# Two-layer conditioned backbone with feed-forward, windowed attention and short-convolution blocks

A Trainium2 kernel in Tile, and a series of changes to it. Each change is traced through the code, then its result is given.

The kernel runs two layers of feed-forward, attention and short-convolution sub-blocks on 256 rows of width 1024, each modulated by vectors computed from a condition. Every large matmul is three F32R products of hi and lo halves, made by `split` (inline for `oT`) on ScalarE and VectorE and accumulated in PSUM banks tagged `mm` and `at`; transposes use `tp`. Weights stream through `wr`, `wh` and `wl` as two-chunk units, while activations share 38 `act` slots. PE is listed in `tc.manual_schedule`, so its work keeps code order, and generators interleave attention steps, projection fillers, a background modulation stream and `Late` closures that `tick` fires. Tile orders the other engines by data dependencies and by slots, which a tile takes at its first write.

## The inputs

The reference program's inputs, by name, type and shape:

~~~text
x: float32 [1, 256, 1024]
c: float32 [1, 1024]
ctx: float32 [1, 256, 1024]
c_ctx: float32 [1024]
ada_w: float32 [2, 1024, 9216]
ada_b: float32 [2, 9216]
ln_g: float32 [2, 3, 1024]
ln_b: float32 [2, 3, 1024]
ffn_w_in: float32 [2, 2, 1024, 5632]
ffn_w_out: float32 [2, 2, 2816, 1024]
na_w_qkv: float32 [1, 1024, 3072]
na_w_out: float32 [1, 1024, 1024]
na_rpb: float32 [1, 16, 15, 31]
sc_w_in: float32 [1, 1024, 3072]
sc_conv: float32 [1, 3, 1024]
sc_w_out: float32 [1, 1024, 1024]
~~~

## The kernel

This version passes the check below.

~~~python
from contextlib import ExitStack
from itertools import islice
import concourse.bass as bass
import concourse.tile as tile
from concourse import mybir
from concourse.masks import make_identity
from concourse._compat import with_exitstack
F32 = mybir.dt.float32
F32R = mybir.dt.float32r
AF = mybir.ActivationFunctionType
ALU = mybir.AluOpType
AX = mybir.AxisListType
PSUM = bass.MemoryType.PSUM
P = 128
D = 1024
FF = 2816
KC = D // P
NH = 16
HD = 64
ALPHA = float((2.0 * 2) ** 0.25)
EPS = 1e-6
NP = FF // 256
UK = 2
KU = KC // UK
UN = UK * 512
NACT = 38
S2 = 7
WB = (4, 6, 6)
PB = {"mm": 3, "at": 3, "tp": 2}
W_EARLY = 60
ADA_LATE = 100
LN_EARLY = 60
LEAD = 6
XAT = 1
LN_LAG = 5
G_LAG = 3
@with_exitstack
def backbone_kernel(
    ctx: ExitStack,
    tc: tile.TileContext,
    x, c, ctxt, c_ctx, ada_w, ada_b, ln_g, ln_b,
    ffn_w_in, ffn_w_out, na_w_qkv, na_w_out, na_rpb_rev,
    sc_w_in, sc_conv, sc_w_out, rope_tab, win_mask, out,
):
    nc = tc.nc
    sync = nc.sync
    cp = ctx.enter_context(tc.tile_pool(name="cp", bufs=1))
    wp = ctx.enter_context(tc.tile_pool(name="wp", bufs=3))
    ap = ctx.enter_context(tc.tile_pool(name="ap", bufs=NACT))
    sp = ctx.enter_context(tc.tile_pool(name="sp", bufs=2))
    pp = ctx.enter_context(tc.tile_pool(name="pp", bufs=4, space=PSUM))
    ctx.enter_context(tc.manual_schedule(engines={mybir.EngineType.PE}))
    phase = tc.tile_pool(name="ph0", bufs=1)
    hp = phase.__enter__()
    uid = [0]
    w_early = [0]
    ext = [0, 0]
    ada_late = [0]
    def nm(s):
        uid[0] += 1
        return f"{s}_{uid[0]}"
    def act(dt=F32, s="a"):
        return ap.tile([P, 512], dt, tag="act", name=nm(s))
    def bank(tag, s):
        return pp.tile([P, 512], F32, tag=tag, bufs=PB[tag], name=nm(s))
    def mmb(s="mm", t=0):
        return bank("at" if t % 2 else "mm", s)
    def tpb(s="tp"):
        return bank("tp", s)
    def split(src, hi, lo):
        nc.scalar.activation(hi, src, AF.Copy)
        nc.vector.tensor_tensor(out=lo, in0=src, in1=hi.bitcast(F32), op=ALU.subtract)
    clock = [0]
    waiting = []
    background = [None, 0.0, 0.0]
    class Late:
        def __init__(self, n, fn):
            self.due, self.fn, self.val, self.done = clock[0] + n, fn, None, False
            waiting.append(self)
        def get(self):
            if not self.done:
                self.done = True
                waiting.remove(self)
                self.val = self.fn()
            return self.val
    def settle():
        while waiting:
            waiting[0].get()
    def bg_step():
        with tc.high_priority(offset=-ada_late[0]):
            if next(background[0], 0) == 0:
                background[0] = None
    def tick(n=1):
        clock[0] += n
        for w in [w for w in waiting if w.due <= clock[0]]:
            w.get()
        background[2] += background[1] * n
        while background[0] is not None and background[2] >= 1:
            background[2] -= 1
            bg_step()
    def set_background(gen, rate):
        background[:] = [gen, rate, 0.0]
    def drain():
        while background[0] is not None:
            bg_step()
    def mmu(ps, ops, first, last):
        n = len(ops)
        for i, (lh, ll, rh, rl) in enumerate(ops):
            nc.tensor.matmul(ps, lh, rh, start=first and i == 0, stop=False)
            nc.tensor.matmul(ps, lh, rl, start=False, stop=False)
        for i, (lh, ll, rh, rl) in enumerate(ops):
            nc.tensor.matmul(ps, ll, rh, start=False, stop=last and i == n - 1)
    def wunit(srcs, kn, s):
        raw = wp.tile([P, UN], F32, tag="wr", bufs=WB[0], name=nm(s + "r"))
        ext[1] += 1
        if ext[0] and ext[1] % 4 == 0:
            hi = hp.tile([P, UN], F32R, tag="whx", bufs=2, name=nm(s + "h"))
            lo = hp.tile([P, UN], F32R, tag="wlx", bufs=2, name=nm(s + "l"))
        else:
            hi = wp.tile([P, UN], F32R, tag="wh", bufs=WB[1], name=nm(s + "h"))
            lo = wp.tile([P, UN], F32R, tag="wl", bufs=WB[2], name=nm(s + "l"))
        rv, hv, lv = (t[:, :kn * 512].rearrange("p (a b) -> p a b", a=kn) for t in (raw, hi, lo))
        with tc.high_priority(offset=w_early[0]):
            for src, c in srcs:
                sync.dma_start(rv[:, :, c:c + src.shape[2]], src)
            split(raw[:, :kn * 512], hi[:, :kn * 512], lo[:, :kn * 512])
        return hv, lv
    def wrows(w, r0, n, c0, s):
        src = w[r0:r0 + n * P, c0:c0 + 512].rearrange("(k p) n -> p k n", p=P)
        return wunit([(src, 0)], n, s)
    def wpair(w, u, c0, c1, s):
        if c1 == c0 + 256:
            return wrows(w, u * UK * P, UK, c0, s)
        src = w[u * UK * P:(u + 1) * UK * P, :].rearrange("(k p) n -> p k n", p=P)
        return wunit([(src[:, :, c0:c0 + 256], 0), (src[:, :, c1:c1 + 256], 256)], UK, s)
    ident = cp.tile([P, P], F32, tag="ident", name="ident")
    make_identity(nc, ident)
    lnc = cp.tile([P, 2], F32, tag="lnc", name="lnc")
    nc.gpsimd.memset(lnc[:, 0:1], EPS)
    nc.gpsimd.memset(lnc[:, 1:2], -0.5)
    cst = cp.tile([P, KC, 32], F32, tag="cst", name="cst")
    nc.vector.memset(cst, 0.0)
    warm = cp.tile([1, 1], F32, tag="warm", name="warm")
    nc.gpsimd.memset(warm, 0.0)
    nc.scalar.activation(warm, warm, AF.Silu)
    crow = cp.tile([16, P], F32, tag="crow", name="crow")
    sync.dma_start(crow[0:8], c[0].rearrange("(a b) -> a b", b=P))
    sync.dma_start(crow[8:16], c_ctx.rearrange("(a b) -> a b", b=P))
    pt = tpb("ctp")
    nc.tensor.transpose(pt[:, 0:16], crow, ident[0:16, 0:16])
    nc.scalar.activation(cst[:, :, 0:2], pt[:, 0:16].rearrange("p (v k) -> p k v", v=2), AF.Silu)
    ones = cp.tile([P, 32], F32, tag="ones", name="ones")
    nc.vector.memset(ones, 1.0)
    sel = cp.tile([P, 4], F32, tag="sel", name="sel")
    idv = ident.rearrange("p (o m e) -> p o m e", o=2, m=2)
    nc.vector.tensor_tensor(out=sel.rearrange("p (m v) -> p m v", m=2), in0=idv[:, 0, :, 0:2],
                            in1=idv[:, 1, :, 0:2], op=ALU.add)
    win_sb = cp.tile([P, 64], F32, tag="wmask", name="wmask")
    rope = cp.tile([P, 2, 4, HD], F32, tag="rope", name="rope")
    scr = [tc.dram_tile([2, 9 * D], F32, name=f"scr{i}") for i in range(2)]
    bscr = tc.dram_tile([NH, 64, 7, 64], F32, name="bscr")
    def ada(vecs):
        acc = {}
        for l, m in dict.fromkeys((l, m) for l, m, _ in vecs):
            for k in range(KC):
                w = hp.tile([P, D], F32, tag="ar", bufs=3, name=nm("ar"))
                sync.dma_start(w, ada_w[l, k * P:(k + 1) * P, m * D:(m + 1) * D])
                for i, vec in enumerate(vecs):
                    if vec[:2] != (l, m):
                        continue
                    if k == 0:
                        acc[i] = [hp.tile([P, 512], F32, tag="acc", bufs=4, name=nm("acc")) for _ in range(2)]
                    sc = cst[:, k, vec[2]:vec[2] + 1]
                    for h in range(2):
                        src, a = w[:, h * 512:(h + 1) * 512], acc[i][h]
                        if k == 0:
                            nc.vector.tensor_scalar(a, src, sc, None, op0=ALU.mult)
                        else:
                            nc.vector.scalar_tensor_tensor(out=a, in0=src, scalar=sc, in1=a,
                                                           op0=ALU.mult, op1=ALU.add)
                yield 1
        n = 2 * len(vecs)
        bt = hp.tile([P, 512], F32, tag="adab", name=nm("adab"))
        for i, (l, m, v) in enumerate(vecs):
            sync.dma_start(bt[64 * i:64 * i + 64],
                           bass.AP(ada_b.tensor, ada_b.offset + (l * 9 + m) * D, [[512, 2], [0, 32], [1, 512]]))
        yield 1
        yield 1
        yield 1
        rows = hp.tile([P, 512], F32, tag="adar", name=nm("adar"))
        ps = tpb("ada")
        for i in range(len(vecs)):
            for h in range(2):
                j = 2 * i + h
                nc.tensor.matmul(ps[32 * j:32 * j + 32, :], ones, acc[i][h], start=True, stop=True)
        nc.vector.tensor_tensor(out=rows[:32 * n], in0=ps[:32 * n], in1=bt[:32 * n], op=ALU.add)
        for i, (l, m, v) in enumerate(vecs):
            sync.dma_start(scr[l][v, m * D:(m + 1) * D].rearrange("(a b) -> a b", b=512),
                           rows[64 * i:64 * i + 64:32, :])
        yield 1
    def stream(*groups):
        for g in groups:
            yield from ada(g)
    def row_bc(src, half, s):
        t = act(F32, s)
        sync.dma_start(t, bass.AP(src.tensor, src.offset + half * 512, [[0, P], [1, 512]]))
        return t
    def mod_rows(l, m, s):
        return [row_bc(scr[l][0, m * D:(m + 1) * D], h, s) for h in range(2)]
    def ln_rows(l, i):
        return ([row_bc(ln_g[l, i], h, "lng") for h in range(2)],
                [row_bc(ln_b[l, i], h, "lnb") for h in range(2)])
    def fold_cols(l, v, m, ln):
        r = sp.tile([32, P], F32, tag="mrow", bufs=2, name=nm("mrow"))
        for i, src in enumerate((scr[l][v, (m + 1) * D:(m + 2) * D], scr[l][v, m * D:(m + 1) * D],
                                 ln_g[ln[0], ln[1]], ln_b[ln[0], ln[1]])):
            sync.dma_start(r[8 * i:8 * i + 8], src.rearrange("(a b) -> a b", b=P))
        def rest():
            ps = tpb("mcT")
            nc.tensor.transpose(ps[:, 0:32], r, ident[0:32, 0:32])
            c = sp.tile([P, 6, KC], F32, tag="gcol", bufs=2, name=nm("gcol"))
            nc.vector.tensor_copy(c[:, 0:4].rearrange("p a b -> p (a b)"), ps[:, 0:32])
            nc.vector.scalar_tensor_tensor(out=c[:, 4], in0=c[:, 0], scalar=1.0, in1=c[:, 2], op0=ALU.add, op1=ALU.mult)
            nc.vector.scalar_tensor_tensor(out=c[:, 5], in0=c[:, 0], scalar=1.0, in1=c[:, 3], op0=ALU.add, op1=ALU.mult)
            nc.vector.tensor_tensor(out=c[:, 5], in0=c[:, 5], in1=c[:, 1], op=ALU.add)
            return c[:, 4], c[:, 5]
        return Late(6, rest)
    def residual(ps, xt, gate, wgt, alpha, stats=None):
        t = sp.tile([P, 512], F32, tag="tmp", bufs=3, name=nm("res"))
        nc.vector.scalar_tensor_tensor(out=t, in0=ps, scalar=wgt, in1=gate, op0=ALU.mult, op1=ALU.mult)
        if alpha is None:
            nc.vector.tensor_tensor(out=xt, in0=xt, in1=t, op=ALU.add)
        else:
            nc.vector.scalar_tensor_tensor(out=xt, in0=xt, scalar=alpha, in1=t, op0=ALU.mult, op1=ALU.add)
        if stats is not None:
            nc.vector.bn_stats(stats, xt)
    def stat_tile():
        return sp.tile([P, 2, 6], F32, tag="stats", bufs=6, name=nm("st"))
    def finish_stats(st):
        mv = sp.tile([P, 2], F32, tag="mv", bufs=6, name=nm("mv"))
        nc.vector.bn_aggr(mv, st)
        rs = sp.tile([P, 1], F32, tag="rs", bufs=6, name=nm("rs"))
        nc.gpsimd.tensor_tensor(out=rs, in0=mv[:, 1:2], in1=lnc[:, 0:1], op=ALU.add)
        nc.gpsimd.tensor_tensor(out=rs, in0=rs, in1=lnc[:, 1:2], op=ALU.pow)
        return mv, rs
    def modulated(z, mv, rs, GB, lag):
        for h in range(2):
            nc.vector.tensor_scalar(z[h], z[h], mv[:, 0:1], rs, op0=ALU.subtract, op1=ALU.mult)
        def rest():
            G, B = GB.get()
            res = []
            for h in range(2):
                ps = tpb("hT")
                for k in range(4):
                    nc.tensor.transpose(ps[:, k * P:(k + 1) * P], z[h][:, k * P:(k + 1) * P], ident)
                t = sp.tile([P, 512], F32, tag="s2", bufs=S2, name=nm("h"))
                with tc.high_priority(offset=LN_EARLY):
                    for k in range(4):
                        nc.scalar.activation(t[:, k * P:(k + 1) * P], ps[:, k * P:(k + 1) * P], AF.Identity,
                                             bias=B[:, 4 * h + k:4 * h + k + 1], scale=G[:, 4 * h + k:4 * h + k + 1])
                    hi, lo = act(F32R, "hTh"), act(F32R, "hTl")
                    split(t, hi, lo)
                res.append((hi, lo))
            return res
        return Late(lag, rest)
    def hsl(hT, k):
        hi, lo = hT.get()[k // 4]
        s = (k % 4) * P
        return hi[:, s:s + P], lo[:, s:s + P]
    def lead_in(np):
        r = range(KU)
        o = [(0, 0, u) for u in r] + [(0, 1, u) for u in r[:2]] + [(1, 0, u) for u in r] + [(1, 1, u) for u in r[:2]]
        o += [(t, 1, u) for u in r[2:] for t in range(2)]
        return o + [(t, p, u) for p in range(2, np) for u in r for t in range(2)]
    def panels(cols, w, hTs, order, done, s):
        units, banks = {}, {}
        for t, p, u in order:
            if (p, u) not in units:
                units[p, u] = wpair(w, u, *cols[p], s)
            if (t, p) not in banks:
                banks[t, p] = mmb(s, t)
            hi, lo = units[p, u]
            ops = [(*hsl(hTs[t], UK * u + i), hi[:, i], lo[:, i]) for i in range(UK)]
            mmu(banks[t, p], ops, u == 0, u == KU - 1)
            if u == KU - 1:
                done(p, t, banks.pop((t, p)))
            yield
            tick()
    def run(gen):
        for _ in gen:
            pass
    def gated(func, finish, s):
        part, res = {}, []
        def done(p, t, bk):
            g = sp.tile([P, 256], F32, tag="s2", bufs=S2, name=nm("sil"))
            nc.scalar.activation(g, bk[:, 0:256], func)
            nc.vector.tensor_tensor(out=g, in0=g, in1=bk[:, 256:512], op=ALU.mult)
            part[p, t] = g
            if t == 1:
                def rest():
                    ps = tpb(s)
                    for i in range(2):
                        g = part.pop((p, i))
                        for j in range(2):
                            nc.tensor.transpose(ps[:, j * 256 + i * P:j * 256 + (i + 1) * P], g[:, j * P:(j + 1) * P], ident)
                    return finish(p, ps)
                res.append(Late(G_LAG, rest))
        return done, res
    def order_skew(nu):
        u = [(n, i) for n in range(2) for i in range(nu)]
        o = []
        for i in range(len(u) + LEAD):
            if i < len(u):
                o.append((0, *u[i]))
            if i >= LEAD:
                o.append((1, *u[i - LEAD]))
        return o
    def order_late(nu):
        e = nu - 1
        banks = ((0, 0), (0, 1), (1, 0))
        o = [(t, n, u) for t, n in banks for u in range(e - 1)]
        o += [(t, n, u) for u in (e - 1, e) for t, n in banks]
        return o + [(1, 1, u) for u in range(nu)]
    def out_gemm(w, lhs, nk, order, evac, s, wrow0=0):
        nu = -(-nk // UK)
        units, banks = {}, {}
        for t, n, u in order:
            k0, kn = u * UK, min(UK, nk - u * UK)
            if (n, u) not in units:
                units[n, u] = wrows(w, wrow0 + k0 * P, kn, n * 512, s)
            if (t, n) not in banks:
                banks[t, n] = mmb(s, t)
            hi, lo = units[n, u]
            mmu(banks[t, n], [(*lhs(k0 + i, t), hi[:, i], lo[:, i]) for i in range(kn)], u == 0, u == nu - 1)
            if u == nu - 1:
                with tc.high_priority(offset=LN_EARLY):
                    evac(t, n, banks[t, n])
            yield
            tick()
    w_in, w_out = ffn_w_in[0, 0], ffn_w_out[0, 0]
    ab0 = [hp.tile([P, 512], F32, tag="acc", bufs=4, name=nm("ab0")) for _ in range(2)]
    for h in range(2):
        nc.vector.memset(ab0[h], 0.0)
        sync.dma_start(ab0[h][0:64], bass.AP(ada_b.tensor, ada_b.offset + h * 512, [[D, 2], [0, 32], [1, 512]]))
    xt = []
    for t in range(4):
        if t < 2:
            xt.append([act(F32, "x") for _ in range(2)])
        else:
            big = hp.tile([P, 2, 512], F32, tag="pt", bufs=4, name=nm("xc"))
            xt.append([big[:, 0], big[:, 1]])
    mcol = cp.tile([P, KC, 2, 2], F32, tag="mcol", name="mcol")
    hT0 = []
    def start_quarter(q):
        ps = tpb("ada")
        for k2 in range(KC // 2):
            w = hp.tile([P, D], F32, tag="ar", bufs=3, name=nm("ar")).rearrange("p (k m c) -> p k m c", k=2, m=2)
            for i in range(2):
                k = 2 * k2 + i
                sync.dma_start(w[:, i], bass.AP(ada_w.tensor, ada_w.offset + k * P * 9 * D + q * 256,
                                                [[9 * D, P], [D, 2], [1, 256]]))
            for j in range(4):
                i, m = j // 2, j % 2
                nc.tensor.matmul(ps[32 * j:32 * j + 32, 0:256], cst[:, 2 * k2 + i, :], w[:, i, m, :],
                                 start=(k2 == 0), stop=(k2 == KC // 2 - 1))
            if k2 % 2:
                yield
            if k2 == XAT:
                for t in range(4):
                    src = x[0] if t < 2 else ctxt[0]
                    sync.dma_start(xt[t][q // 2][:, (q % 2) * 256:(q % 2 + 1) * 256],
                                   src[(t % 2) * P:(t % 2 + 1) * P, q * 256:(q + 1) * 256])
        rows = sp.tile([P, 256], F32, tag="s2", bufs=S2, name=nm("rows"))
        nc.vector.tensor_tensor(out=rows, in0=ps[:, 0:256], in1=ab0[q // 2][:, (q % 2) * 256:(q % 2 + 1) * 256], op=ALU.add)
        def xT(k):
            px = tpb("xT")
            for t in range(4):
                nc.tensor.transpose(px[:, t * P:(t + 1) * P], xt[t][k // 4][:, (k % 4) * P:(k % 4 + 1) * P], ident)
            return px
        def mod(k, px):
            t = sp.tile([P, 512], F32, tag="s2", bufs=S2, name=nm("h"))
            for v in range(2):
                nc.vector.tensor_scalar(t[:, v * 256:(v + 1) * 256], px[:, v * 256:(v + 1) * 256],
                                        mcol[:, k, 1, v:v + 1], mcol[:, k, 0, v:v + 1], op0=ALU.mult, op1=ALU.add)
            hi, lo = act(F32R, "h0h"), act(F32R, "h0l")
            split(t, hi, lo)
            hT0.append((hi, lo))
        px = xT(2 * q)
        yield
        pc = tpb("mc")
        for i in range(2):
            nc.tensor.matmul(pc[:, 4 * i:4 * i + 4], rows[:, i * P:(i + 1) * P], sel, start=True, stop=True)
        pv = pc[:, 0:8].rearrange("p (k m v) -> p k m v", k=2, m=2)
        nc.vector.tensor_copy(mcol[:, 2 * q:2 * q + 2, 0, :], pv[:, :, 0, :])
        nc.vector.tensor_scalar(mcol[:, 2 * q:2 * q + 2, 1, :], pv[:, :, 1, :], 1.0, None, op0=ALU.add)
        mod(2 * q, px)
        yield
        mod(2 * q + 1, xT(2 * q + 1))
        yield
    def f0_mm(ps, units, j, z, ks):
        s = slice(z * 256 + j * P, z * 256 + (j + 1) * P)
        for k in ks:
            hi, lo = units[k // UK]
            lh, ll = hi[:, k % UK, s], lo[:, k % UK, s]
            nc.tensor.matmul(ps, lh, hT0[k][0], start=(k == 0), stop=False)
            nc.tensor.matmul(ps, lh, hT0[k][1], start=False, stop=False)
            nc.tensor.matmul(ps, ll, hT0[k][0], start=False, stop=(k == KC - 1))
    def f0_gate(bk):
        t = sp.tile([P, 512], F32, tag="s2", bufs=S2, name=nm("sil0"))
        nc.scalar.activation(t, bk[0], AF.Silu)
        nc.vector.tensor_tensor(out=t, in0=t, in1=bk[1], op=ALU.mult)
        hi, lo = act(F32R, "gh"), act(F32R, "gl")
        split(t, hi, lo)
        return hi, lo
    def w1(p, us=range(KU)):
        return [wpair(w_in, u, p * 256, FF + p * 256, "w1") for u in us]
    def bias_scratch():
        wm = win_sb.unsqueeze(1).to_broadcast([P, 7, 64])
        for h2 in range(NH // 2):
            raw = sp.tile([P, 7, 64], F32, tag="s2", bufs=S2, name=nm("braw"))
            for i in range(2):
                sync.dma_start(raw[64 * i:64 * i + 64],
                               bass.AP(na_rpb_rev.tensor, na_rpb_rev.offset + (2 * h2 + i) * 465 + 4 * 31 - 48,
                                       [[1, 64], [31, 7], [1, 64]]))
            bt = sp.tile([P, 7, 64], F32, tag="s2", bufs=S2, name=nm("bprep"))
            nc.vector.tensor_tensor(out=bt, in0=raw[:, :, ::-1], in1=wm, op=ALU.add)
            sync.dma_start(bscr[2 * h2:2 * h2 + 2].rearrange("h c a b -> (h c) a b"), bt)
    u0, u1 = [], []
    b0 = [[mmb("f0", z) for z in range(2)] for _ in range(2)]
    b1 = [mmb("f0", z) for z in range(2)]
    run(start_quarter(0))
    for q in range(4):
        nxt = start_quarter(q + 1) if q < 3 else iter(())
        u0 += w1(0, [q])
        u1 += w1(1, [q])
        ks = (2 * q, 2 * q + 1)
        for bk, un, j, z in [(b0[j][z], u0, j, z) for j in range(2) for z in range(2)] + [(b1[z], u1, 0, z) for z in range(2)]:
            f0_mm(bk, un, j, z, ks)
            next(nxt, 0)
        run(nxt)
    sync.dma_start(win_sb, win_mask)
    sync.dma_start(rope, rope_tab.rearrange("(t p) a b -> p t a b", p=P))
    w_early[0] = W_EARLY
    set_background(stream([(0, 2, 0), (0, 2, 1)], [(0, 3, 0), (0, 3, 1)], [(0, 4, 0), (0, 4, 1)],
                          [(0, 5, 0), (0, 6, 0)], [(0, 7, 0), (0, 8, 0)], [(1, 0, 0)]), 0.45)
    ada_late[0] = 0
    stats, gates, hTs = {}, [], {}
    GB = None
    parts = ((0, 4), (4, 8), (8, NP))
    for fh, (p0, p1) in enumerate(parts):
        gT = []
        for p in range(p0, p1):
            units = u0 if p == 0 else u1 if p == 1 else w1(p)
            for j in range(2):
                if p == 0:
                    bk = b0[j]
                elif p == 1 and j == 0:
                    bk = b1
                else:
                    bk = []
                    for z in range(2):
                        bk.append(mmb("f0", z))
                        for k in range(0, KC, 2):
                            f0_mm(bk[z], units, j, z, (k, k + 1))
                            tick()
                gT.append(f0_gate(bk))
        if fh == 0:
            bias_scratch()
            for v in range(2):
                big = hp.tile([P, 2, 512], F32, tag="pt", bufs=4, name=nm("gate"))
                sync.dma_start(big.rearrange("p a b -> p (a b)"),
                               bass.AP(scr[0].tensor, scr[0][v, 2 * D:3 * D].offset, [[0, P], [1, D]]))
                gates.append([big[:, 0], big[:, 1]])
            background[1] = 0.4
            ada_late[0] = ADA_LATE
        def evac(t, n, bank, fh=fh):
            if fh < 2:
                residual(bank, xt[t][n], gates[t // 2][n], 0.5, None if fh else ALPHA)
                return
            if n == 0:
                stats[t] = stat_tile()
            residual(bank, xt[t][n], gates[t // 2][n], 0.5, None, stats[t][:, n])
            if n == 1:
                mv, rs = finish_stats(stats[t])
                hTs[t] = modulated(xt[t], mv, rs, GB[t // 2], LN_LAG + (1 if t else 0))
        if fh == 2:
            drain()
            GB = [fold_cols(0, v, 3, (0, 0)) for v in range(2)]
        nk = 2 * (p1 - p0)
        order = [(t, n, u) for n in range(2) for t in range(4) for u in range(nk // UK)]
        run(out_gemm(w_out, lambda k, t: (gT[k][0][:, t * P:(t + 1) * P], gT[k][1][:, t * P:(t + 1) * P]),
                     nk, order, evac, "w2", wrow0=p0 * 256))
    def new_x(l, i):
        lnr = ln_rows(l, i)
        for t in range(2):
            for h in range(2):
                nc.vector.tensor_tensor(out=xt[t][h], in0=xt[t][h], in1=lnr[0][h], op=ALU.mult)
                nc.vector.tensor_tensor(out=xt[t][h], in0=xt[t][h], in1=lnr[1][h], op=ALU.add)
    def sub_end(w, lhs, nk, l, i, gm, wgt, nxt, s, order):
        gate = mod_rows(l, gm, "gate")
        lnr = None if nxt else ln_rows(l, i)
        GB = fold_cols(nxt[0], 0, nxt[1], (l, i)) if nxt else None
        st, hTs = {}, [None, None]
        def evac(t, n, bank):
            if n == 0:
                st[t] = stat_tile()
            residual(bank, xt[t][n], gate[n], wgt, ALPHA, st[t][:, n])
            if n == 1:
                mv, rs = finish_stats(st[t])
                if nxt:
                    hTs[t] = modulated(xt[t], mv, rs, GB, LN_LAG + t)
                else:
                    for h in range(2):
                        nc.vector.scalar_tensor_tensor(out=xt[t][h], in0=xt[t][h], scalar=mv[:, 0:1], in1=lnr[0][h],
                                                       op0=ALU.subtract, op1=ALU.mult)
                    for h in range(2):
                        nc.vector.scalar_tensor_tensor(out=xt[t][h], in0=xt[t][h], scalar=rs, in1=lnr[1][h],
                                                       op0=ALU.mult, op1=ALU.add)
                        sync.dma_start(out[0, t * P:(t + 1) * P, h * 512:(h + 1) * 512], xt[t][h])
        return out_gemm(w, lhs, nk, order, evac, s), hTs, (lambda: new_x(l, i))
    def lhs_T(tl):
        def f(k, t):
            s = (k % 2) * 256 + t * P
            g = tl[k // 2]
            hi, lo = g.get() if isinstance(g, Late) else g
            return hi[:, s:s + P], lo[:, s:s + P]
        return f
    def ffn(hTs, later, l, j, i, gm, nxt):
        def finish(p, ps):
            hi, lo = act(F32R, "gh"), act(F32R, "gl")
            split(ps, hi, lo)
            return hi, lo
        done, gT = gated(AF.Silu, finish, "gT")
        def done2(p, t, bk):
            done(p, t, bk)
            if p == 1 and t == 1:
                later()
        run(panels([(p * 256, FF + p * 256) for p in range(NP)], ffn_w_in[l, j], hTs, lead_in(NP), done2, "w1"))
        drain()
        g, hTs, later = sub_end(ffn_w_out[l, j], lhs_T(gT), 2 * NP, l, i, gm, 0.5, nxt, "w2", order_skew(NP))
        run(g)
        return hTs, later
    def roped(src, t, which, nh):
        n = nh * HD
        C = rope[:, t, 2 * which, :]
        S = rope[:, t, 2 * which + 1, :].rearrange("p (a b e) -> p a b e", a=2, b=2)
        r1 = sp.tile([P, n], F32, tag="s2", bufs=S2, name=nm("r1"))
        r2 = sp.tile([P, n], F32, tag="tmp", bufs=3, name=nm("r2"))
        nc.vector.tensor_tensor(out=r1.rearrange("p (h d) -> p h d", h=nh), in0=src.rearrange("p (h d) -> p h d", h=nh),
                                in1=C.unsqueeze(1).to_broadcast([P, nh, HD]), op=ALU.mult)
        bv = src.rearrange("p (h a b e) -> p h a b e", h=nh, a=2, b=2)
        rv = r2.rearrange("p (h a b e) -> p h a b e", h=nh, a=2, b=2)
        for b in range(2):
            nc.vector.tensor_tensor(out=rv[:, :, :, b, :], in0=bv[:, :, :, 1 - b, :],
                                    in1=S[:, :, b, :].unsqueeze(1).to_broadcast([P, nh, 2, 16]), op=ALU.mult)
        nc.vector.tensor_tensor(out=r1, in0=r1, in1=r2, op=ALU.add)
        return r1
    def bias_tile(h, qt):
        bt = hp.tile([P, 256], F32, tag="bias", bufs=6, name=nm("bias"))
        for i in range(2):
            r = 2 * qt + i
            bias_dma[:] = [sync.dma_start(bt[64 * i:64 * i + 64], bscr[h, :, 3 - r:7 - r, :].rearrange("c a b -> c (a b)"))]
        return bt
    w_qkv = na_w_qkv[0]
    def tile_panel(c0, c1, hl, s, each):
        units = []
        for t, hT in enumerate(hl):
            bk = mmb(s)
            for u in range(KU):
                if t == 0:
                    units.append(wpair(w_qkv, u, c0, c1, s))
                hi, lo = units[u]
                mmu(bk, [(*hsl(hT, UK * u + i), hi[:, i], lo[:, i]) for i in range(UK)], u == 0, u == KU - 1)
                if u == KU - 1:
                    each(t, bk)
                yield
                tick()
    def kv_quarter(g, res):
        krs, v = [], []
        vt = [(act(F32R, "vh"), act(F32R, "vl")) for _ in range(2)]
        def each(t, bk):
            if t < 2:
                krs.append(roped(bk[:, 0:256], t, 1, 4))
            else:
                r1 = sp.tile([P, 256], F32, tag="s2", bufs=S2, name=nm("kc"))
                nc.scalar.activation(r1, bk[:, 0:256], AF.Copy)
                krs.append(r1)
            s = slice((t % 2) * 256, (t % 2) * 256 + 256)
            vh, vl = vt[t // 2]
            split(bk[:, 256:512], vh[:, s], vl[:, s])
            v.append((vh[:, s], vl[:, s]))
        yield from tile_panel(D + g * 256, 2 * D + g * 256, [hTs[t] for t in range(4)], "wkv", each)
        def rest():
            kT = []
            for j in range(2):
                ps = tpb("kT")
                for t in range(4):
                    nc.tensor.transpose(ps[:, t * P:(t + 1) * P], krs[t][:, j * P:(j + 1) * P], ident)
                hi, lo = act(F32R, "kTh"), act(F32R, "kTl")
                split(ps, hi, lo)
                kT.append((hi, lo))
            return kT
        res.append((Late(1, rest), v))
    def q_half(g, res):
        qrs = []
        yield from tile_panel(g * 512, g * 512 + 256, [hTs[0], hTs[1]], "wq", lambda t, bk: qrs.append(roped(bk, t, 0, 8)))
        def rest():
            qT = []
            for j in range(2):
                ps = tpb("qT")
                for i in range(2):
                    for t in range(2):
                        nc.tensor.transpose(ps[:, i * 256 + t * P:i * 256 + (t + 1) * P],
                                            qrs[t][:, (2 * j + i) * P:(2 * j + i + 1) * P], ident)
                hi, lo = act(F32R, "qTh"), act(F32R, "qTl")
                split(ps, hi, lo)
                qT.append((hi, lo))
            return qT
        res.append(Late(2, rest))
    oT = []
    bias_dma = []
    KV, Q = [], []
    def scores(h, qt):
        bt = bias_tile(h, qt)
        S = bank("at", "S")
        hq = h % 8
        p0 = 64 * (h % 2)
        ch = hq // 2
        qh, ql = Q[h // 8].get()[ch // 2]
        qs = slice((ch % 2) * 256 + qt * P, (ch % 2) * 256 + (qt + 1) * P)
        kh, kl = KV[h // 4][0].get()[(h % 4) // 2]
        ps = slice(p0, p0 + 64)
        mmu(S, [(qh[ps, qs], ql[ps, qs], kh[ps, :], kl[ps, :])], True, True)
        nc.vector.tensor_tensor(out=S[:, 0:256], in0=S[:, 0:256], in1=bt, op=ALU.add)
        mx = hp.tile([P, 3], F32, tag="mx", bufs=6, name=nm("mx"))
        nc.vector.tensor_reduce(out=mx[:, 0:1], in_=S, axis=AX.X, op=ALU.max, negate=True)
        pr = hp.tile([P, 512], F32, tag="pr", bufs=3, name=nm("pr"))
        nc.scalar.activation(pr, S, AF.Exp, bias=mx[:, 0:1], accum_out=mx[:, 1:2])
        nc.vector.reciprocal(mx[:, 2:3], mx[:, 1:2])
        nc.scalar.activation(pr, pr, AF.Copy, scale=mx[:, 2:3])
        return pr
    PT = {}
    def probs_T(h, qt, pr):
        if qt == 0:
            PT[h] = [hp.tile([P, 4, 256], F32R, tag="pt", bufs=4, name=nm("pT")) for _ in range(2)]
        pth, ptl = PT[h]
        pt = tpb("PT")
        for k in range(4):
            nc.tensor.transpose(pt[:, k * P:(k + 1) * P], pr[:, k * P:(k + 1) * P], ident)
        split(pt.rearrange("p (k q) -> p k q", k=4), pth[:, :, qt * P:(qt + 1) * P], ptl[:, :, qt * P:(qt + 1) * P])
    def values(h):
        pth, ptl = PT.pop(h)
        p0, hl = 64 * (h % 2), h % 4
        v = KV[h // 4][1]
        o = mmb("o")
        mmu(o[0:64, 0:256], [(*(z[:, hl * 64:(hl + 1) * 64] for z in v[k]), pth[:, k], ptl[:, k]) for k in range(4)], True, True)
        gch = h // 2
        if len(oT) <= gch // 2:
            pool = (lambda s: hp.tile([P, 512], F32R, tag="oT", bufs=6, name=nm(s))) if len(oT) < 3 else (lambda s: act(F32R, s))
            oT.append((pool("oTh"), pool("oTl")))
        oh, ol = oT[gch // 2]
        cs = slice((gch % 2) * 256, (gch % 2) * 256 + 256)
        nc.scalar.activation(oh[p0:p0 + 64, cs], o[0:64, 0:256], AF.Copy)
        nc.vector.tensor_tensor(out=ol[p0:p0 + 64, cs], in0=o[0:64, 0:256], in1=oh[p0:p0 + 64, cs].bitcast(F32),
                                op=ALU.subtract)
    phase.__exit__(None, None, None)
    phase = tc.tile_pool(name="ph1", bufs=1)
    hp = phase.__enter__()
    run(kv_quarter(0, KV))
    run(q_half(0, Q))
    new_x(0, 0)
    def filler():
        yield from kv_quarter(1, KV)
        yield from q_half(1, Q)
        yield from kv_quarter(2, KV)
        yield from kv_quarter(3, KV)
    def last_filler():
        with tc.issue_after(bias_dma[-1].ins):
            gen, nh, lt = sub_end(na_w_out[0], lhs_T(oT), KC, 0, 1, 5, 1.0, (0, 6), "wo", order_late(KU))
        box.extend([nh, lt])
        yield from gen
    box = []
    fill = filler()
    rate = [2.8] * 6 + [3.2] * 8 + [2.2] * 8 + [9.9] * 2 + [1.0] * 12
    credit = 0.0
    steps = [(h, qt) for h in range(NH) for qt in range(2)]
    prs = {}
    LAG = 2
    fin = None
    def fill_some(n):
        for _ in range(n):
            if next(fill, 0) == 0:
                break
    for i in range(len(steps) + LAG + 1):
        if i < len(steps):
            prs[i] = scores(*steps[i])
        credit += rate[min(i, len(rate) - 1)]
        n = int(credit)
        credit -= n
        if i >= 24 and fin is None:
            run(fill)
            fin = last_filler()
            fill = islice(fin, 9)
        fill_some((n + 1) // 2)
        if 0 <= i - LAG < len(steps):
            probs_T(*steps[i - LAG], prs.pop(i - LAG))
        fill_some(n // 2)
        j = i - LAG - 1
        if j >= 0 and steps[j][1] == 1:
            values(steps[j][0])
    run(fill)
    run(fin)
    phase.__exit__(None, None, None)
    hTs, later = box
    phase = tc.tile_pool(name="ph2", bufs=1)
    hp = phase.__enter__()
    ext[0] = 1
    set_background(stream([(1, 1, 0), (1, 2, 0)], [(1, 3, 0)]), 0.35)
    hTs, later = ffn(hTs, later, 0, 1, 2, 8, (1, 0))
    set_background(stream([(1, 4, 0), (1, 5, 0)], [(1, 6, 0)]), 0.35)
    hTs, later = ffn(hTs, later, 1, 0, 0, 2, (1, 3))
    set_background(stream([(1, 7, 0)]), 0.4)
    srow = cp.tile([24, P], F32, tag="srow", name="srow")
    sync.dma_start(srow, sc_conv[0].rearrange("j (k p) -> (j k) p", p=P))
    taps = cp.tile([P, 3, KC], F32, tag="taps", name="taps")
    def taps_rest():
        ps = tpb("scT")
        nc.tensor.transpose(ps[:, 0:24], srow, ident[0:24, 0:24])
        nc.vector.tensor_copy(taps.rearrange("p j k -> p (j k)"), ps[:, 0:24])
    taps_late = Late(8, taps_rest)
    w = sc_w_in[0]
    bT = [None] * 4
    bs = {}
    def conv(n, ps):
        taps_late.get()
        y = sp.tile([P, 512], F32, tag="s2", bufs=S2, name=nm("y"))
        for j in range(2):
            k = 2 * n + j
            u = ps[:, j * 256:(j + 1) * 256]
            yj = y[:, j * 256:(j + 1) * 256]
            nc.vector.tensor_scalar(yj, u, taps[:, 1, k:k + 1], None, op0=ALU.mult)
            nc.vector.scalar_tensor_tensor(out=yj[:, 1:256], in0=u[:, 0:255], scalar=taps[:, 0, k:k + 1],
                                           in1=yj[:, 1:256], op0=ALU.mult, op1=ALU.add)
            nc.vector.scalar_tensor_tensor(out=yj[:, 0:255], in0=u[:, 1:256], scalar=taps[:, 2, k:k + 1],
                                           in1=yj[:, 0:255], op0=ALU.mult, op1=ALU.add)
        nc.vector.tensor_tensor(out=y, in0=y, in1=bT[n].get(), op=ALU.mult)
        hi, lo = act(F32R, "yh"), act(F32R, "yl")
        split(y, hi, lo)
        return hi, lo
    cdone, yT = gated(AF.Copy, lambda p, ps: conv(p - 2, ps), "uT")
    def done(p, t, bk):
        if p >= 2:
            return cdone(p, t, bk)
        b = sp.tile([P, 512], F32, tag="s2", bufs=S2, name=nm("bs"))
        nc.scalar.activation(b, bk, AF.Copy)
        bs[p, t] = b
        if t == 1:
            for j in range(2):
                def rest(j=j):
                    ps = tpb("bT")
                    for i in range(2):
                        for t in range(2):
                            nc.tensor.transpose(ps[:, i * 256 + t * P:i * 256 + (t + 1) * P],
                                                bs[p, t][:, (2 * j + i) * P:(2 * j + i + 1) * P], ident)
                    b = act(F32, "bT")
                    nc.scalar.activation(b, ps, AF.Copy)
                    return b
                bT[2 * p + j] = Late(G_LAG, rest)
            if p == 1:
                later()
    cols = [(0, 256), (512, 768)] + [(D + n * 256, 2 * D + n * 256) for n in range(4)]
    run(panels(cols, w, hTs, lead_in(6), done, "wc"))
    drain()
    set_background(stream([(1, 8, 0)]), 0.35)
    g, hTs, later = sub_end(sc_w_out[0], lhs_T(yT), KC, 1, 1, 5, 1.0, (1, 6), "wo", order_late(KU))
    run(g)
    ffn(hTs, later, 1, 1, 2, 8, None)
    settle()
    phase.__exit__(None, None, None)
_INS = ["x", "c", "ctx", "c_ctx", "ada_w", "ada_b", "ln_g", "ln_b", "ffn_w_in", "ffn_w_out",
        "na_w_qkv", "na_w_out", "na_rpb", "sc_w_in", "sc_conv", "sc_w_out"]
def _shape_constants():
    import numpy as np
    t = np.arange(256)
    inv = 10000.0 ** (-np.arange(16) / 16)
    ar = (t // 64)[:, None] * inv[None]
    ac = (t % 64)[:, None] * inv[None]
    cos = np.stack([np.cos(ar), np.cos(ac)], 1).astype(np.float32)
    sin = np.stack([np.sin(ar), np.sin(ac)], 1).astype(np.float32)
    C = np.stack([cos, cos], 2).reshape(256, 64)
    S = np.stack([-sin, sin], 2).reshape(256, 64)
    q = np.float32(0.125)
    rope = np.stack([C * q, S * q, C, S], 1).astype(np.float32)
    qc = np.arange(64)
    w0 = np.clip(qc - 8, 0, 48)
    ok = (qc[None] >= w0[:, None]) & (qc[None] < w0[:, None] + 16)
    m = np.where(ok, 0.0, -1e30).astype(np.float32)
    return rope, np.concatenate([m, m], 0)
def kernel(**inputs):
    import numpy as np
    import concourse.bacc as bacc
    from concourse.bass_utils import run_bass_kernel_spmd
    nc = bacc.Bacc("TRN2", target_bir_lowering=False, num_devices=1)
    arrays, args = {}, []
    def add(name, a):
        a = np.ascontiguousarray(a)
        arrays[f"in_{name}_dram"] = a
        args.append(nc.dram_tensor(f"in_{name}_dram", a.shape, mybir.dt.from_np(a.dtype), kind="ExternalInput").ap())
    for name in _INS:
        a = np.asarray(inputs[name])
        if name == "na_rpb":
            a = a[0, :, :, ::-1]
        add(name, a)
    rope, mask = _shape_constants()
    add("rope", rope)
    add("mask", mask)
    args.append(nc.dram_tensor("out_0_dram", (1, 256, D), F32, kind="ExternalOutput").ap())
    with tile.TileContext(nc) as tc:
        backbone_kernel(tc, *args)
    r = run_bass_kernel_spmd(nc, [arrays], core_ids=[0])
    return r.results[0]["out_0_dram"]
~~~

## The check

Each version is built for the chip and then run in the instruction-level simulator with its race detector on. The run must end, and the outputs must be finite and agree with the reference within bounds. A version can fail by a data race (a PSUM bank conflict among them), a semaphore race, a deadlock, NaN or inf, wrong values, a read of memory that it has not written, or a refusal by the build. The simulator fills memory that was never written with NaN and refuses most reads of bytes that still belong to an earlier tile. Tile gives a tile its slot at its first write; tiles of one tag take their slots in the order in which the code first writes them, while other ready work may be reordered; a deadlock over slots is found when the kernel is built.

## Change 1, to the kernel above

~~~diff
--- before.py
+++ after.py
@@ -556,7 +556,7 @@
         nc.vector.tensor_tensor(out=r1, in0=r1, in1=r2, op=ALU.add)
         return r1
     def bias_tile(h, qt):
-        bt = hp.tile([P, 256], F32, tag="bias", bufs=6, name=nm("bias"))
+        bt = hp.tile([P, 256], F32, tag="bias", bufs=4, name=nm("bias"))
         for i in range(2):
             r = 2 * qt + i
             bias_dma[:] = [sync.dma_start(bt[64 * i:64 * i + 64], bscr[h, :, 3 - r:7 - r, :].rearrange("c a b -> c (a b)"))]
~~~

The change lowers `bufs` of the `bias` tag in `bias_tile` from 6 to 4. Two things are to be checked: whether each `bias` slot is released by the add into `S` in `scores` before the tile four calls later needs it, and whether the `sync` loads that `tc.issue_after(bias_dma[-1].ins)` holds back never wait on a `bias` slot whose release depends on them.

Each `scores` call fills one `bias` tile with two `sync.dma_start` halves; its only reader is the add into `S[:, 0:256]`. With 4 slots, step i's tile waits for step i-4's add. That add follows step i-4's matmuls, which PE keeps ahead of step i. Their `at` bank comes from an earlier `S`, read by `tensor_reduce` and `Exp`, or for the first steps from the finished `w2` GEMM. The `Exp` of a step j needs a `pr` slot, released by `probs_T` of step j-3, traced in iteration j-1. Every link points backward, so the slot comes free.

`last_filler` is first resumed at i = 24, so `bias_dma[-1]` is step 24's second load, whose slot needs step 20's add. Inside the block `sub_end` traces six loads: two gate rows and four `mrow` pieces. `Late(6, rest)` puts the `mrow` transpose on PE after step 30's scores, and `evac` reads the gates only at u = 3, beyond the 9 units of `islice(fin, 9)`. The adds of steps 20 to 27, which release slots for steps 24 to 31, need none of the six.

Verdict: it passes the check.

Result: the version passed the check.

## Change 2, on top of change 1

~~~diff
--- before.py
+++ after.py
@@ -32,6 +32,10 @@
 LN_EARLY = 60
 LEAD = 6
 XAT = 1
+A_LAG = 3
+A_PRE = 4
+NX_AT = 6
+R0, R1, R2, R3 = 2.8, 3.2, 2.2, 1.0
 LN_LAG = 5
 G_LAG = 3
 @with_exitstack
@@ -634,7 +638,7 @@
         nc.vector.tensor_tensor(out=S[:, 0:256], in0=S[:, 0:256], in1=bt, op=ALU.add)
         mx = hp.tile([P, 3], F32, tag="mx", bufs=6, name=nm("mx"))
         nc.vector.tensor_reduce(out=mx[:, 0:1], in_=S, axis=AX.X, op=ALU.max, negate=True)
-        pr = hp.tile([P, 512], F32, tag="pr", bufs=3, name=nm("pr"))
+        pr = hp.tile([P, 512], F32, tag="pr", bufs=4, name=nm("pr"))
         nc.scalar.activation(pr, S, AF.Exp, bias=mx[:, 0:1], accum_out=mx[:, 1:2])
         nc.vector.reciprocal(mx[:, 2:3], mx[:, 1:2])
         nc.scalar.activation(pr, pr, AF.Copy, scale=mx[:, 2:3])
@@ -656,8 +660,8 @@
         mmu(o[0:64, 0:256], [(*(z[:, hl * 64:(hl + 1) * 64] for z in v[k]), pth[:, k], ptl[:, k]) for k in range(4)], True, True)
         gch = h // 2
         if len(oT) <= gch // 2:
-            pool = (lambda s: hp.tile([P, 512], F32R, tag="oT", bufs=6, name=nm(s))) if len(oT) < 3 else (lambda s: act(F32R, s))
-            oT.append((pool("oTh"), pool("oTl")))
+            oT.append([hp.tile([P, 512], F32R, tag="oT", bufs=6, name=nm("oT")) if len(oT) < 3 else act(F32R, "oT")
+                       for _ in range(2)])
         oh, ol = oT[gch // 2]
         cs = slice((gch % 2) * 256, (gch % 2) * 256 + 256)
         nc.scalar.activation(oh[p0:p0 + 64, cs], o[0:64, 0:256], AF.Copy)
@@ -666,13 +670,12 @@
     phase.__exit__(None, None, None)
     phase = tc.tile_pool(name="ph1", bufs=1)
     hp = phase.__enter__()
+    run(q_half(0, Q))
     run(kv_quarter(0, KV))
-    run(q_half(0, Q))
-    new_x(0, 0)
     def filler():
         yield from kv_quarter(1, KV)
+        yield from kv_quarter(2, KV)
         yield from q_half(1, Q)
-        yield from kv_quarter(2, KV)
         yield from kv_quarter(3, KV)
     def last_filler():
         with tc.issue_after(bias_dma[-1].ins):
@@ -681,17 +684,20 @@
         yield from gen
     box = []
     fill = filler()
-    rate = [2.8] * 6 + [3.2] * 8 + [2.2] * 8 + [9.9] * 2 + [1.0] * 12
+    rate = [R0] * 6 + [R1] * 8 + [R2] * 8 + [9.9] * 2 + [R3] * 12
     credit = 0.0
     steps = [(h, qt) for h in range(NH) for qt in range(2)]
     prs = {}
-    LAG = 2
+    LAG = A_LAG
     fin = None
     def fill_some(n):
         for _ in range(n):
             if next(fill, 0) == 0:
                 break
+    fill_some(A_PRE)
     for i in range(len(steps) + LAG + 1):
+        if i == NX_AT:
+            new_x(0, 0)
         if i < len(steps):
             prs[i] = scores(*steps[i])
         credit += rate[min(i, len(rate) - 1)]
~~~

The change reorders the attention fillers, runs `fill_some(A_PRE)` first, moves `new_x` to step `NX_AT`, raises `LAG` to 3 and `pr` to 4 buffers. Two things are to be checked: whether `KV` and `Q` hold each entry before `scores` indexes it, and whether the `act` slots for `new_x` and `kv_quarter(2)` come free without needing PE work queued behind their `mm` and `tp` banks.

`Q[0]` and `KV[0]` are appended by the two `run` calls before the loop. The filler's panels yield 16, 16, 8 and 16 times, so `KV[1]`, `KV[2]`, `Q[1]` and `KV[3]` are appended on resumes 17, 33, 41 and 57. With `A_PRE` = 4 plus the credit, 27, 50 and 83 resumes are allowed before steps 8, 16 and 24, which first index them. The lists hold.

Resume 33 ends step 9, so `Late(1, rest)` of `kv_quarter(2)` fires in step 10's first fill, ahead of step 7's `probs_T`. Live `act` tiles are 16 `hT`, 4 `x`, 2 of `Q[0]`, 4 k and 4 v of `KV[1]`, 4 v of `KV[0]` and 4 v of `KV[2]`: all 38.

`rest` transposes into two `tp` banks, all there are, and its `split` needs an `act` slot for `kTh`. The next slots come from the first k pair of `KV[1]`, last read by step 11's `scores`, and from `KV[0]`'s v, after `values(3)` in step 11. On PE both follow step 7's `probs_T`, whose transpose needs a `tp` bank, held until `split` runs. The remaining `act` holders have readers later still on PE. The circle is closed.

Verdict: it deadlocks.

Result: the version deadlocked.

~~~text
DeadlockException: Deadlock detected!
Tile wkvh_836_4422 (needed by I-4426, InstActivation from kernel.py::75) is waiting for a slot of tag 'wh' of pool 'wp' (bufs=6); all of that tag's slots are held by wkvh_823_4371, wkvh_826_4384, wqh_777_4175, wqh_791_4234, wqh_794_4246, wqh_798_4265.
[cut]
~~~

## Change 3, on top of change 1

~~~diff
--- before.py
+++ after.py
@@ -25,13 +25,19 @@
 UN = UK * 512
 NACT = 38
 S2 = 7
-WB = (4, 6, 6)
+WB = (4, 5, 5)
 PB = {"mm": 3, "at": 3, "tp": 2}
 W_EARLY = 60
 ADA_LATE = 100
 LN_EARLY = 60
 LEAD = 6
 XAT = 1
+A_LAG = 2
+A_PRE = 2
+R0 = 2.4
+R1 = 2.9
+R2 = 2.1
+R3 = 1.0
 LN_LAG = 5
 G_LAG = 3
 @with_exitstack
@@ -113,9 +119,9 @@
     def wunit(srcs, kn, s):
         raw = wp.tile([P, UN], F32, tag="wr", bufs=WB[0], name=nm(s + "r"))
         ext[1] += 1
-        if ext[0] and ext[1] % 4 == 0:
-            hi = hp.tile([P, UN], F32R, tag="whx", bufs=2, name=nm(s + "h"))
-            lo = hp.tile([P, UN], F32R, tag="wlx", bufs=2, name=nm(s + "l"))
+        if ext[0] and ext[1] % 8 in (2, 5, 7):
+            hi = hp.tile([P, UN], F32R, tag="whx", bufs=3, name=nm(s + "h"))
+            lo = hp.tile([P, UN], F32R, tag="wlx", bufs=3, name=nm(s + "l"))
         else:
             hi = wp.tile([P, UN], F32R, tag="wh", bufs=WB[1], name=nm(s + "h"))
             lo = wp.tile([P, UN], F32R, tag="wl", bufs=WB[2], name=nm(s + "l"))
@@ -158,6 +164,7 @@
     win_sb = cp.tile([P, 64], F32, tag="wmask", name="wmask")
     rope = cp.tile([P, 2, 4, HD], F32, tag="rope", name="rope")
     scr = [tc.dram_tile([2, 9 * D], F32, name=f"scr{i}") for i in range(2)]
+    xscr = tc.dram_tile([2 * P, D], F32, name="xscr")
     bscr = tc.dram_tile([NH, 64, 7, 64], F32, name="bscr")
     def ada(vecs):
         acc = {}
@@ -201,15 +208,15 @@
     def stream(*groups):
         for g in groups:
             yield from ada(g)
-    def row_bc(src, half, s):
-        t = act(F32, s)
+    def row_bc(src, half, s, pool=None):
+        t = pool(s) if pool else act(F32, s)
         sync.dma_start(t, bass.AP(src.tensor, src.offset + half * 512, [[0, P], [1, 512]]))
         return t
     def mod_rows(l, m, s):
         return [row_bc(scr[l][0, m * D:(m + 1) * D], h, s) for h in range(2)]
-    def ln_rows(l, i):
-        return ([row_bc(ln_g[l, i], h, "lng") for h in range(2)],
-                [row_bc(ln_b[l, i], h, "lnb") for h in range(2)])
+    def ln_rows(l, i, pool=None):
+        return ([row_bc(ln_g[l, i], h, "lng", pool) for h in range(2)],
+                [row_bc(ln_b[l, i], h, "lnb", pool) for h in range(2)])
     def fold_cols(l, v, m, ln):
         r = sp.tile([32, P], F32, tag="mrow", bufs=2, name=nm("mrow"))
         for i, src in enumerate((scr[l][v, (m + 1) * D:(m + 2) * D], scr[l][v, m * D:(m + 1) * D],
@@ -490,8 +497,10 @@
         order = [(t, n, u) for n in range(2) for t in range(4) for u in range(nk // UK)]
         run(out_gemm(w_out, lambda k, t: (gT[k][0][:, t * P:(t + 1) * P], gT[k][1][:, t * P:(t + 1) * P]),
                      nk, order, evac, "w2", wrow0=p0 * 256))
-    def new_x(l, i):
-        lnr = ln_rows(l, i)
+    def s2t(s):
+        return sp.tile([P, 512], F32, tag="s2", bufs=S2, name=nm(s))
+    def new_x(l, i, pool=None):
+        lnr = ln_rows(l, i, pool)
         for t in range(2):
             for h in range(2):
                 nc.vector.tensor_tensor(out=xt[t][h], in0=xt[t][h], in1=lnr[0][h], op=ALU.mult)
@@ -540,11 +549,15 @@
         g, hTs, later = sub_end(ffn_w_out[l, j], lhs_T(gT), 2 * NP, l, i, gm, 0.5, nxt, "w2", order_skew(NP))
         run(g)
         return hTs, later
+    def rtile(n):
+        if n == 256:
+            return hp.tile([P, n], F32, tag="kr", bufs=8, name=nm("kr"))
+        return sp.tile([P, n], F32, tag="s2", bufs=S2, name=nm("qr"))
     def roped(src, t, which, nh):
         n = nh * HD
         C = rope[:, t, 2 * which, :]
         S = rope[:, t, 2 * which + 1, :].rearrange("p (a b e) -> p a b e", a=2, b=2)
-        r1 = sp.tile([P, n], F32, tag="s2", bufs=S2, name=nm("r1"))
+        r1 = rtile(n)
         r2 = sp.tile([P, n], F32, tag="tmp", bufs=3, name=nm("r2"))
         nc.vector.tensor_tensor(out=r1.rearrange("p (h d) -> p h d", h=nh), in0=src.rearrange("p (h d) -> p h d", h=nh),
                                 in1=C.unsqueeze(1).to_broadcast([P, nh, HD]), op=ALU.mult)
@@ -582,7 +595,7 @@
             if t < 2:
                 krs.append(roped(bk[:, 0:256], t, 1, 4))
             else:
-                r1 = sp.tile([P, 256], F32, tag="s2", bufs=S2, name=nm("kc"))
+                r1 = rtile(256)
                 nc.scalar.activation(r1, bk[:, 0:256], AF.Copy)
                 krs.append(r1)
             s = slice((t % 2) * 256, (t % 2) * 256 + 256)
@@ -634,7 +647,7 @@
         nc.vector.tensor_tensor(out=S[:, 0:256], in0=S[:, 0:256], in1=bt, op=ALU.add)
         mx = hp.tile([P, 3], F32, tag="mx", bufs=6, name=nm("mx"))
         nc.vector.tensor_reduce(out=mx[:, 0:1], in_=S, axis=AX.X, op=ALU.max, negate=True)
-        pr = hp.tile([P, 512], F32, tag="pr", bufs=3, name=nm("pr"))
+        pr = hp.tile([P, 512], F32, tag="pr", bufs=4, name=nm("pr"))
         nc.scalar.activation(pr, S, AF.Exp, bias=mx[:, 0:1], accum_out=mx[:, 1:2])
         nc.vector.reciprocal(mx[:, 2:3], mx[:, 1:2])
         nc.scalar.activation(pr, pr, AF.Copy, scale=mx[:, 2:3])
@@ -676,21 +689,30 @@
         yield from kv_quarter(3, KV)
     def last_filler():
         with tc.issue_after(bias_dma[-1].ins):
+            for t in range(2):
+                for h in range(2):
+                    xt[t][h] = act(F32, "x")
+                    sync.dma_start(xt[t][h], xscr[t * P:(t + 1) * P, h * 512:(h + 1) * 512])
             gen, nh, lt = sub_end(na_w_out[0], lhs_T(oT), KC, 0, 1, 5, 1.0, (0, 6), "wo", order_late(KU))
         box.extend([nh, lt])
         yield from gen
     box = []
     fill = filler()
-    rate = [2.8] * 6 + [3.2] * 8 + [2.2] * 8 + [9.9] * 2 + [1.0] * 12
+    rate = [R0] * 6 + [R1] * 9 + [R2] * 7 + [9.9] * 2 + [R3] * 12
     credit = 0.0
     steps = [(h, qt) for h in range(NH) for qt in range(2)]
     prs = {}
-    LAG = 2
+    LAG = A_LAG
     fin = None
     def fill_some(n):
         for _ in range(n):
             if next(fill, 0) == 0:
                 break
+    new_x(0, 0, s2t)
+    for t in range(2):
+        for h in range(2):
+            sync.dma_start(xscr[t * P:(t + 1) * P, h * 512:(h + 1) * 512], xt[t][h])
+    fill_some(A_PRE)
     for i in range(len(steps) + LAG + 1):
         if i < len(steps):
             prs[i] = scores(*steps[i])
~~~

The change parks `xt` in `xscr` during attention, moves rope and `new_x` tiles to other pools, resizes the weight pools and retunes the filler. Two things are to be checked: whether the `xscr` reloads follow the stores and every later reader uses the reloaded `xt`, and whether the weight units live at once in each GEMM order fit `wh`, `wl`, `whx` and `wlx`.

Four `sync` stores copy `xt[t][h]` into `xscr`, and four loads in `last_filler` read the same rows and columns. Both go through one Tile tensor, so each load depends on its store. The loads rebind entries of the list `xt`, which `evac` indexes when it runs, so later readers take the reloaded tiles.

Weight units fit. The first panels keep four of `u1` plus one of `u0`, and `order_late` keeps five. `order_skew` with `LEAD` = 6 keeps seven, of which residues 2, 5, 7 modulo 8 leave at most 5 in `wh` and 3 in `whx`; `lead_in` keeps six.

The line `new_x(0, 0)` after `run(q_half(0, Q))` still stands, and the diff adds `new_x(0, 0, s2t)` before the stores. Each multiplies `xt` in place by `ln_g[0, 0]` and adds `ln_b[0, 0]`. From the normalised z, the first leaves z·g + b and the second z·g² + b·g + b. `xscr` parks that, and `residual` scales it by `ALPHA`. The residual stream is wrong wherever g is not 1 or b is not 0, and the error reaches `out`.

Verdict: it gives wrong values.

Result: the version gave wrong values.

~~~text
output 0 (1, 256, 1024): relative error 2.832e-02 (under 2e-2 is asked for); farthest at (0, 237, 241): 3.7923851013183594 for 4.014116287231445
~~~

## Change 4, on top of change 1

~~~diff
--- before.py
+++ after.py
@@ -25,13 +25,17 @@
 UN = UK * 512
 NACT = 38
 S2 = 7
-WB = (4, 6, 6)
+WB = (4, 5, 5)
 PB = {"mm": 3, "at": 3, "tp": 2}
 W_EARLY = 60
 ADA_LATE = 100
 LN_EARLY = 60
 LEAD = 6
 XAT = 1
+A_LAG = 3
+A_PRE = 4
+NX_AT = 6
+R0, R1, R2, R3 = 2.8, 3.2, 2.2, 1.0
 LN_LAG = 5
 G_LAG = 3
 @with_exitstack
@@ -113,9 +117,9 @@
     def wunit(srcs, kn, s):
         raw = wp.tile([P, UN], F32, tag="wr", bufs=WB[0], name=nm(s + "r"))
         ext[1] += 1
-        if ext[0] and ext[1] % 4 == 0:
-            hi = hp.tile([P, UN], F32R, tag="whx", bufs=2, name=nm(s + "h"))
-            lo = hp.tile([P, UN], F32R, tag="wlx", bufs=2, name=nm(s + "l"))
+        if ext[0] and ext[1] % 8 in (2, 5, 7):
+            hi = hp.tile([P, UN], F32R, tag="whx", bufs=3, name=nm(s + "h"))
+            lo = hp.tile([P, UN], F32R, tag="wlx", bufs=3, name=nm(s + "l"))
         else:
             hi = wp.tile([P, UN], F32R, tag="wh", bufs=WB[1], name=nm(s + "h"))
             lo = wp.tile([P, UN], F32R, tag="wl", bufs=WB[2], name=nm(s + "l"))
@@ -540,11 +544,15 @@
         g, hTs, later = sub_end(ffn_w_out[l, j], lhs_T(gT), 2 * NP, l, i, gm, 0.5, nxt, "w2", order_skew(NP))
         run(g)
         return hTs, later
+    def rtile(n):
+        if n == 256:
+            return hp.tile([P, n], F32, tag="kr", bufs=8, name=nm("kr"))
+        return sp.tile([P, n], F32, tag="s2", bufs=S2, name=nm("qr"))
     def roped(src, t, which, nh):
         n = nh * HD
         C = rope[:, t, 2 * which, :]
         S = rope[:, t, 2 * which + 1, :].rearrange("p (a b e) -> p a b e", a=2, b=2)
-        r1 = sp.tile([P, n], F32, tag="s2", bufs=S2, name=nm("r1"))
+        r1 = rtile(n)
         r2 = sp.tile([P, n], F32, tag="tmp", bufs=3, name=nm("r2"))
         nc.vector.tensor_tensor(out=r1.rearrange("p (h d) -> p h d", h=nh), in0=src.rearrange("p (h d) -> p h d", h=nh),
                                 in1=C.unsqueeze(1).to_broadcast([P, nh, HD]), op=ALU.mult)
@@ -582,7 +590,7 @@
             if t < 2:
                 krs.append(roped(bk[:, 0:256], t, 1, 4))
             else:
-                r1 = sp.tile([P, 256], F32, tag="s2", bufs=S2, name=nm("kc"))
+                r1 = rtile(256)
                 nc.scalar.activation(r1, bk[:, 0:256], AF.Copy)
                 krs.append(r1)
             s = slice((t % 2) * 256, (t % 2) * 256 + 256)
@@ -634,7 +642,7 @@
         nc.vector.tensor_tensor(out=S[:, 0:256], in0=S[:, 0:256], in1=bt, op=ALU.add)
         mx = hp.tile([P, 3], F32, tag="mx", bufs=6, name=nm("mx"))
         nc.vector.tensor_reduce(out=mx[:, 0:1], in_=S, axis=AX.X, op=ALU.max, negate=True)
-        pr = hp.tile([P, 512], F32, tag="pr", bufs=3, name=nm("pr"))
+        pr = hp.tile([P, 512], F32, tag="pr", bufs=4, name=nm("pr"))
         nc.scalar.activation(pr, S, AF.Exp, bias=mx[:, 0:1], accum_out=mx[:, 1:2])
         nc.vector.reciprocal(mx[:, 2:3], mx[:, 1:2])
         nc.scalar.activation(pr, pr, AF.Copy, scale=mx[:, 2:3])
@@ -656,8 +664,8 @@
         mmu(o[0:64, 0:256], [(*(z[:, hl * 64:(hl + 1) * 64] for z in v[k]), pth[:, k], ptl[:, k]) for k in range(4)], True, True)
         gch = h // 2
         if len(oT) <= gch // 2:
-            pool = (lambda s: hp.tile([P, 512], F32R, tag="oT", bufs=6, name=nm(s))) if len(oT) < 3 else (lambda s: act(F32R, s))
-            oT.append((pool("oTh"), pool("oTl")))
+            oT.append([hp.tile([P, 512], F32R, tag="oT", bufs=6, name=nm("oT")) if len(oT) < 3 else act(F32R, "oT")
+                       for _ in range(2)])
         oh, ol = oT[gch // 2]
         cs = slice((gch % 2) * 256, (gch % 2) * 256 + 256)
         nc.scalar.activation(oh[p0:p0 + 64, cs], o[0:64, 0:256], AF.Copy)
@@ -666,9 +674,8 @@
     phase.__exit__(None, None, None)
     phase = tc.tile_pool(name="ph1", bufs=1)
     hp = phase.__enter__()
+    run(q_half(0, Q))
     run(kv_quarter(0, KV))
-    run(q_half(0, Q))
-    new_x(0, 0)
     def filler():
         yield from kv_quarter(1, KV)
         yield from q_half(1, Q)
@@ -681,17 +688,20 @@
         yield from gen
     box = []
     fill = filler()
-    rate = [2.8] * 6 + [3.2] * 8 + [2.2] * 8 + [9.9] * 2 + [1.0] * 12
+    rate = [R0] * 6 + [R1] * 8 + [R2] * 8 + [9.9] * 2 + [R3] * 12
     credit = 0.0
     steps = [(h, qt) for h in range(NH) for qt in range(2)]
     prs = {}
-    LAG = 2
+    LAG = A_LAG
     fin = None
     def fill_some(n):
         for _ in range(n):
             if next(fill, 0) == 0:
                 break
+    fill_some(A_PRE)
     for i in range(len(steps) + LAG + 1):
+        if i == NX_AT:
+            new_x(0, 0)
         if i < len(steps):
             prs[i] = scores(*steps[i])
         credit += rate[min(i, len(rate) - 1)]
~~~

The change shrinks `wh` and `wl`, enlarges `whx` and `wlx`, adds a `kr` tag, runs fillers ahead, delays `new_x` to `NX_AT` and sets `LAG` to 3. Two things are to be checked: whether `act` slots for `kv_quarter(2)` come free without needing a `values` call that waits on `mm` banks, and whether live weight units fit the five `wh` and `wl` slots.

`A_PRE` plus the credit gives 27 resumes through step 7, 30 through step 8 and 33 through step 9. `kv_quarter(1)` takes 16 and `q_half(1)` 8, so resume 25 opens `kv_quarter(2)`. Its t = 0 bank is complete at resume 28, t = 1 at 32, and resume 33 opens t = 2: all 3 `mm` banks.

At resume 28 the live `act` tiles are 16 `hT`, 4 `x`, 2 of `Q[0]`, 4 of `Q[1]`, 4 k and 4 v of `KV[1]` and 4 v of `KV[0]`: 38 of 38. The t = 0 `split` needs a slot for its first `vh`; t = 1 writes the same tile. The next slots are the first k pair of `KV[1]`, last read by step 11's `scores`, and `KV[0]`'s v, released by `values(3)` in step 11. On PE both follow `values(2)` in step 9, whose `mmb("o")` needs an `mm` bank. Two banks wait for `split`, and the third's remaining matmuls stand behind `values(2)`. So `vh` waits for step 11's PE work, that for `values(2)`, and that for `vh`.

Weight units are no obstacle: `tile_panel` keeps four live and `order_late` five. The build still cannot place `vh`.

Verdict: it deadlocks.

Result: the version deadlocked.

~~~text
DeadlockException: Deadlock detected!
Tile wkvh_832_4402 (needed by I-4406, InstActivation from kernel.py::75) is waiting for a slot of tag 'wh' of pool 'wp' (bufs=5); all of that tag's slots are held by wkvh_757_4041, wkvh_763_4063, wkvh_772_4094, wkvh_780_4136, wkvh_823_4371.
Tile wor_949_4958 (needed by I-4961, InstDMACopy from kernel.py::129) is waiting for a slot of tag 'wr' of pool 'wp' (bufs=4); all of that tag's slots are held by wkvr_831_4401, wkvr_835_4421, wkvr_842_4448, wor_940_4924.
[cut]
~~~

## Change 5, to the kernel above

~~~diff
--- before.py
+++ after.py
@@ -454,8 +454,6 @@
             for j in range(2):
                 if p == 0:
                     bk = b0[j]
-                elif p == 1 and j == 0:
-                    bk = b1
                 else:
                     bk = []
                     for z in range(2):
@@ -472,7 +470,6 @@
                                bass.AP(scr[0].tensor, scr[0][v, 2 * D:3 * D].offset, [[0, P], [1, D]]))
                 gates.append([big[:, 0], big[:, 1]])
             background[1] = 0.4
-            ada_late[0] = ADA_LATE
         def evac(t, n, bank, fh=fh):
             if fh < 2:
                 residual(bank, xt[t][n], gates[t // 2][n], 0.5, None if fh else ALPHA)
~~~

The change recomputes panel 1's first half from `u1` in fresh banks instead of reading `b1`, and leaves `ada_late[0]` at 0. Two things are to be checked: whether the `b1` banks, written but never read, are released in time for the fresh `mm` and `at` banks, and whether `bg_step` at offset 0 throughout creates no slot wait that depends on itself.

After the q loop `mm` and `at` each hold three tiles, one each from `b0[0]`, `b0[1]` and `b1`. The last accessor of `b1[z]` is its k = 7 matmul in the q = 3 pass, and Tile's release depends only on accessors. That matmul precedes panel 1 on PE, so both banks come free for the fresh `mmb("f0", z)`. The fresh sums read `u1`, which the j = 1 half reads later anyway, so no weight unit lives longer. `start=(k == 0)` opens them; the Trainium skill's PSUM page states that a first matmul clears the bank's written bits and overwrites, so `b1`'s leftovers do not enter the same 24 products.

`ada_late[0]` sets only the offset in `tc.high_priority`; first writes of one tag keep code order. `ar`, `acc`, `adab`, `adar` and the `tp` bank of `ada` wait for readers traced earlier, including the `rows` adds that free `ab0`. None of those readers needs the waiting tile. Panel 1 adds 8 ticks: 48 at 0.45 give 21 steps, and the gate rows are stored in step 12, before `gates` loads them.

Verdict: it passes the check.

Result: the version passed the check.
